# A change to a kernel

A Trainium2 kernel in raw Bass. Each change is traced through the code before it is run; then its result is given, and at the end why.

## The inputs

From the reference program:

~~~python
D_MODEL = 1024
BATCH = 1
SEQ = 1024
DEPTH = 1
PLE_DIM = 256
MLA_HEADS = 8
QK_NOPE = 64
QK_ROPE = 32
V_HEAD = 64
Q_LORA = 384
KV_LORA = 256
ROPE_THETA = 10000.0
Q_BLOCK = 128
SSM_WIDTH = 512
SSM_GROUP = 16
SSM_GROUPS = SSM_WIDTH // SSM_GROUP
SSM_STATE = 64
DT_MIN = 1e-3
DT_MAX = 1e-1
D_FF = 2816
LN_EPS = 1e-5
RMS_EPS = 1e-6
ALPHA = (2.0 * DEPTH) ** 0.25
BETA = (8.0 * DEPTH) ** -0.25
MLA_WIDTH = MLA_HEADS * V_HEAD
SPLIT_POINTS = (Q_LORA,
                Q_LORA + KV_LORA,
                Q_LORA + KV_LORA + QK_ROPE,
                Q_LORA + KV_LORA + QK_ROPE + SSM_WIDTH,
                Q_LORA + KV_LORA + QK_ROPE + SSM_WIDTH + D_MODEL)
IN_COLS = Q_LORA + KV_LORA + QK_ROPE + SSM_WIDTH + 2 * D_MODEL
_first_inputs = first_inputs
_narrow_inputs = first_inputs
CTX_LEN = 256
GRID_W = 64
N_MIXERS = 4
BRANCH_W = D_MODEL // 2
MIX_W = N_MIXERS * BRANCH_W
HEAD_DIM = 64
N_HEADS_A = BRANCH_W // HEAD_DIM
A_CONV = 4
RG_C = 8.0
B_CONV = 3
def setup_inputs(seed=0):
    out = dict(first_inputs(seed))
    for name, value in second_inputs(seed + 1).items():
        if name != "x":
            out[name + "_2"] = value
    return out
def setup_inputs(seed=0):
    import zlib
    import numpy as np
    out = dict(_drawn_inputs(seed))
    spreads = {}
    factors = {'ctx_2': 64.0,
     'c_ctx_2': 64.0,
     'mod_b_2': 8.0,
     'norm_g_2': 8.0,
     'a_wr_2': 64.0,
     'a_br_2': 64.0,
     'a_wi_2': 52.696,
     'a_bi_2': 64.0,
     'a_lam_2': 40.088,
     'b_conv_2': 3.737,
     'c_conv_2': 25.252,
     'c_ln_g_2': 200.0,
     'c_ln_b_2': 200.0,
     'c_pw_2': 7.765,
     'c_pw_b_2': 200.0,
     'd_w_2': 4.682,
     'd_b_2': 200.0,
     'd_scale_2': 31.169,
     'a_conv_2': 8.0}
    for name, (base, spread) in spreads.items():
        noise = np.random.default_rng([zlib.crc32(name.encode()), seed]).standard_normal(out[name].shape)
        drawn = base * np.exp(spread * noise) if base else spread * noise
        out[name] = __import__('jax').numpy.asarray(drawn.astype(out[name].dtype))
    for name, factor in factors.items():
        out[name] = (out[name] * factor).astype(out[name].dtype)
    return out
~~~

## The kernel

This version passes the check below. Parts that the changes do not touch are left out, as marked.

~~~python
import itertools
import numpy as np
import concourse.bass as bass
from concourse import mybir
from concourse.alu_op_type import AluOpType as ALU
F32 = mybir.dt.float32
F32R = mybir.dt.float32r
I32 = mybir.dt.int32
ACT = mybir.ActivationFunctionType
AX = mybir.AxisListType
ALPHA = 2.0 ** 0.25
LN_EPS = 1e-5
# ... lines 13 to 23 left out
class Signal:
    def __init__(self, sem, step):
        self.sem, self.step, self.n, self.at, self.strict = sem, step, 0, {}, False
    def inc(self, *event):
        self.n += self.step
        self.at[event] = self.n
        return self.sem, self.step
    def same(self, *event):
        self.at[event] = self.n
# ... lines 33 to 37 left out
    def wait_ge(self, *events):
        for sem, value in events:
            if value > self.seen.get(sem.name, 0):
                self.seen[sem.name] = value
                self.do.wait_ge(sem, value)
class Silent:
    def wait_ge(self, *a, **k):
        return self
# ... lines 46 to 50 left out
        self.n, self.at, self.ends, self.slot, self.before = n, 0, {}, {}, {}
# ... lines 52 to 56 left out
    def take(self, use, *ends):
        i = self.at % self.n
        self.at += 1
        self.slot[use], self.before[use] = i, self.ends.get(i, ())
        self.ends[i] = ends
        return i
# ... lines 63 to 68 left out
    def take(self):
        self.taken += 1
        return self.taken - 1
# ... lines 72 to 88 left out
def half(h):
    return slice(512 * h, 512 * h + 512)
# ... lines 91 to 95 left out
def build(nc, t, plan):
# ... lines 97 to 102 left out
    mm = signal("matmul_done", 1)
    ac = signal("activation_done", 1)
    ve = signal("vector_done", 1)
# ... lines 106 to 108 left out
    def dma(name):
        return signal("dma_" + name, 16)
# ... lines 111 to 123 left out
    XS = at("XS", 88, [128, 2, 8, 1024], F32R)
    XSf = at("XSf", 88, [128, 2, 8, 1024], F32)
# ... lines 126 to 194 left out
    RW = at("RW", 168, [128, 6, 1024], F32)
# ... lines 196 to 204 left out
    EPS = {LN_EPS: COLB[:, 312:313], RMS_EPS: COLB[:, 313:314]}
# ... lines 206 to 210 left out
    DX2, DC = scratch("DX2", (128, 8, 1024)), scratch("DC", (16, 128, 1024))
# ... lines 212 to 215 left out
    def blk(u, c, w=128):
        return WS[:, u % NSPLIT, 0, c:c + w], WS[:, u % NSPLIT, 1, c:c + w]
    def raw(u, c=0, w=1024):
        return RAW[:, u % NRAW, c:c + w]
    def loaded(u):
        return dma(f"unit{u % NRAW}")(u)
    def bank(*use):
        return PS[:, banks.slot.get(use, 0), :]
    def tmp(*use):
# ... lines 225 to 230 stand in the diff
        if name == "ln4":
            return SQ[k][:]
        return XSf[:, 0, k, half(h)]
    def var_bank(name, h):
        return bank(name, "var", h) if name in LNS else bank("sq", name, h)
    def out_part(p):
        return slice(0, 512) if p == 0 else slice(256 + 256 * p, 512 + 256 * p)
    def held_part(p):
        return HELD[:, 0, :] if p == 0 else HELD[:, 1, 256 * p - 256:256 * p]
# ... lines 240 to 265 left out
    def cat_use(row, h):
        name = ("za", "zb", "cp", "zd")[row // 4]
        return name, row % 4, h
    def cat_in(row, h):
        return stored(*cat_use(row, h))
    def tensor(e):
# ... lines 272 to 285 left out
        def release(u):
            w.left.add(u)
            mm.same("unit", u)
        def product8(u, h, use, tag, pair=xs_pair, beside=False, within=False):
# ... lines 290 to 292 left out
            for k in range(8):
                if within and k == 4:
                    hook()
                e.wait_ge(ac("xs", tag, k, h), ve("xs", tag, k, h))
# ... lines 297 to 413 left out
        def latents():
            us = {i: w.take() for i in (1, 2, 0, 3, 4, 5)}
            for n, (i, h) in enumerate(LATENTS):
# ... lines 417 to 421 left out
                for k in range(8):
                    if k == 4 and n in (0, 2):
                        hook()
                    e.wait_ge(ac("xs", "ln1", k, h), ve("xs", "ln1", k, h))
# ... lines 426 to 435 left out
        def u_rows():
            us = [w.take() for _ in range(4)]
            for p in range(2):
                rows = range(4 * p, 4 * p + 4)
                for s in rows:
                    banks.take(("ub", s), (ac, "uk", s))
                for j, u in enumerate(us):
                    e.wait_ge(w_hi(u), w_lo(u))
                    for k in (2 * j, 2 * j + 1):
                        for h in range(2):
                            e.wait_ge(ac("xs", "ln1", k, h), ve("xs", "ln1", k, h))
                    for s in rows:
# ... lines 448 to 450 left out
                        for q in range(2):
                            x = XS[:, :, 2 * j + q, :].rearrange("p a (n s) -> p a s n", s=8)
# ... lines 453 to 458 left out
        def taps(c):
            def pair(rows, d_, gp, q0, q1):
                tables = CA[(c + 1) % 2]
                return [(BB[rows, r, 16 * d_ + gp, :], tables[rows, d_, r, gp - 4 * c, q0:q1, :].rearrange("p q c -> p (q c)"))
                        for r in range(2)]
            for j2 in range(2):
# ... lines 465 to 469 left out
                for par, use in enumerate(uses):
                    rows, ps, items = slice(64 * par, 64 * par + 64), bank(*use)[0:16], []
                    for j in range(2):
                        gp, o = 4 * c + 2 * j2 + j, 256 * j
                        items += group(ps[:, o + 112:o + 240], pair(rows, 0, gp, 0, 8), last=False)
                        items += group(ps[:, o + 112:o + 128], pair(rows, 1, gp, 8, 9), first=False)
                        items += group(ps[:, o:o + 112], pair(rows, 1, gp, 1, 8))
# ... lines 477 to 531 left out
        def state_outputs():
            for g8 in range(4):
# ... lines 534 to 538 left out
                for par, use in enumerate(uses):
                    rows, items = slice(64 * par, 64 * par + 64), []
                    for j in range(4):
                        gp, pairs = 4 * g8 + j, []
                        for r in range(2):
                            pairs.append((S[rows, gp, r, :], CZ[g8][0][rows, r, j, :]))
                            pairs.append((S[rows, 16 + gp, r, :], CZ[g8][1][rows, r, j, :]))
# ... lines 546 to 611 left out
        def attention():
# ... lines 613 to 638 left out
            def heads_v(b, i):
# ... lines 640 to 646 left out
                for j in range(2):
                    rows = slice(256 * i + 128 * j, 256 * i + 128 * j + 128)
                    pairs = [((CKV[:, 0, k, rows], CKV[:, 1, k, rows]), blk(uv, 512 * k + 256 * b, 256)) for k in range(2)]
# ... lines 650 to 708 left out
            mm.same("att_end")
# ... lines 710 to 748 left out
        def embed():
# ... lines 750 to 752 left out
            for n, (m, h) in enumerate(EMBED):
                us = first if n < 12 else again
                up_ = us["ab"[m // 4]]
# ... lines 756 to 785 left out
        def first_planes():
# ... lines 787 to 789 left out
            for h in range(2):
                for i, (u, (name, sig, end)) in enumerate(zip(us, names)):
# ... lines 792 to 794 left out
                    for k in range(8):
                        if k == 4 and h == 0 and i < 2:
                            next(steps)
                        e.wait_ge(ac("xs", "h", k, h), ve("xs", "h", k, h))
# ... lines 799 to 804 left out
        def mixer():
# ... lines 806 to 825 left out
            for m in range(4):
                plane(m, ("zc", ac, "zc"))
        def c_norm():
# ... lines 829 to 831 left out
                e.wait_ge(ve("ones"), ve("cvs", 3, h), *banks.free(use))
                mms([(bank(*use), ones[:], HELD[:, h, :], True, True)]).then_inc(*mm.inc(*use))
            def squared(h):
                use = ("sq", "c", h)
                banks.take(use, (ac, "rs", "c", h))
                e.wait_ge(ve("cq", h, 3), *banks.free(use))
                mms([(bank(*use), ones[:], tmp("sq", "c", h, 0), True, True)]).then_inc(*mm.inc("sq", "c", h, 3))
            for h in range(2):
                mean(h)
            yield
# ... lines 842 to 848 stand in the diff
                for m in ms:
                    u = w.take()
                    for h in range(2):
                        use = ("ab", m, h)
                        banks.take(use, (ve, *use))
                        product8(u, h, use, "ab", beside=True)
                    release(u)
            side = c_norm()
            ab_pass((0, 5, 6, 7))
            for j in range(2):
# ... lines 859 to 883 left out
            for m in range(8):
                use = ("co", m, 0)
                banks.take(use, (ve, *use))
                product(us[m // 2], 512 * (m % 2), 4, XS[:, 0], XS[:, 1], 0, use, ac("cr", 3), ve("cr", 3))
# ... lines 888 to 905 left out
            for p in (1, 2):
                for m in range(4):
# ... lines 908 to 910 left out
                    mms(group3(bank(*use)[:, 0:256], [(blk(u, 512 * (m % 2) + 128 * k), (XS[:, 0, k, out_part(p)], XS[:, 1, k, out_part(p)]))
# ... lines 912 to 946 left out
    def scalar(e):
        d, w, side = e.do, Units(plan), iter(())
        def act(out, x, f, bias=0.0, scale=1.0):
            return d.activation(out, x, f, bias=bias, scale=scale)
# ... lines 951 to 960 left out
        def halves():
            while (n := w.next_half()) is not None:
# ... lines 963 to 965 left out
                act(WS[:, n % NSPLIT, 0, :], raw(n), ACT.Copy).then_inc(*w_hi.inc(n))
        def release(*us):
            w.left.update(us)
            halves()
# ... lines 970 to 978 left out
        def root(name, h, n, eps, var, end=None, width=512):
            use = ("rs", name, h)
            tmps.take(use, (ve, *(end or use)))
            e.wait_ge(var, ve("eps"), *tmps.free(use))
            act(tmp(*use)[:, 0:width], var_bank(name, h)[:, 0:width], ACT.Sqrt, bias=EPS[eps], scale=1.0 / n).then_inc(*ac.inc(*use))
        def norm(name, h, dead, to_xs=True):
# ... lines 985 to 992 left out
            root(name, h, 1024, LN_EPS, mm(name, "var", 7, h))
            yield
            for k in range(8 if to_xs else 0):
# ... lines 996 to 998 left out
                act(XS[:, 0, k, half(h)], X[:, k, half(h)], ACT.Identity, bias=col(name + "_b", k)).then_inc(
                    *ac.inc("xs", name, k, h))
# ... lines 1001 to 1003 left out
        def ffn(name, with_mod):
            nonlocal side
            mods = 0
            def up(fis):
                us = {fi: (w.take(), w.take()) for fi in fis}
                for h in range(2):
                    for fi in fis:
# ... lines 1011 to 1018 left out
                        act(HS[:, fi % NHS, 0, half(h)], tmp(*use2), ACT.Copy).then_inc(*ac.inc(name, "hs", fi, h))
                        if h:
                            release(*us[fi])
            def mod_unit(n):
                m, q = divmod(n, 4)
                w.left.add(w.take())
                if q == 3:
# ... lines 1026 to 1028 left out
                    act(HELD[0:4, m % 2, :], PS[0:4, 7, :], ACT.Copy).then_inc(*ac.inc("mod", m))
# ... lines 1030 to 1056 left out
            if not with_mod:
                for h in range(2):
                    for k in range(2):
                        e.wait_ge(dma("pe")("pe"))
                        act(pes(k, h)[0], HSf[:, 2 * k + h, 1, 0:512], ACT.Copy).then_inc(*ac.inc("pes", k, h))
        def latents():
            us = {i: w.take() for i in (1, 2, 0, 3, 4, 5)}
            def copy(n):
                i, h = LATENTS[n]
                e.wait_ge(mm("lat", i, h), mm("ln1", "dn", 4, 7, 1))
                act(LAT[:, i, half(h)], bank("lat", i, h), ACT.Copy).then_inc(*ac.inc("lat", i, h))
                if h:
                    release(us[i])
            def biased(h):
                for k in range(8):
                    x = X[:, k, half(h)]
                    e.wait_ge(ve("xs", "ln1", k, h), ac("xs", "ln1", k, h))
# ... lines 1074 to 1096 left out
            for h in range(2):
                root("kv", h, 256, RMS_EPS, mm("sq", "kv", h, 1), ("lat", "kv", 1, h))
# ... lines 1099 to 1103 left out
            root("q", 0, 384, RMS_EPS, mm("sq", "q", 0, 2), ("lat", "q", 2, 0))
# ... lines 1105 to 1107 left out
            root("q", 1, 384, RMS_EPS, mm("sq", "q", 1, 2), ("lat", "q", 2, 1))
        def u_rows():
            us = [w.take() for _ in range(4)]
            for s in range(8):
                e.wait_ge(mm("ub", 3, s), dma("lat")("q"))
                act(UK[:, :, s, :], bank("ub", s).rearrange("p (g c) -> p g c", c=16), ACT.Copy).then_inc(*ac.inc("uk", s))
            release(*us)
        def taps(c):
            for j2 in range(2):
                for par in range(2):
                    e.wait_ge(mm("tp", c, j2), dma(f"kmd{c % 2}")("st", c - 2, 7) if c > 1 else dma("spill_x")("x"))
                    act(TP[c % 2][:, 4 * j2 + par:4 * j2 + par + 3:2, :],
                        bank("tp", c, j2, par)[0:16].rearrange("p (g k) -> p g k", g=2)[:, :, 0:240],
                        ACT.Copy).then_inc(*ac.inc("tp", c, j2, par))
        def u_turn(g4):
            e.wait_ge(mm("ubt", g4), mm("tp", 3, 1), dma("ca1")("st", 3, 1))
            act(UB[:, 4 * g4:4 * g4 + 4, :], bank("ubt", g4).rearrange("p (g k) -> p g k", k=128), ACT.Copy).then_inc(
                *ac.inc("ubt", g4))
        def bt_turn(c):
            for i in range(2):
                e.wait_ge(mm("bt", c, i), mm("s", c - 2, 1) if c > 1 else mm("ubt", 7))
                act(BW[c % 2][:, 2 * i:2 * i + 2], bank("bt", c, i).rearrange("p (g r k) -> p g r k", r=2, k=128),
                    ACT.Copy).then_inc(*ac.inc("bt", c, i))
        def states(c):
            d_ = c // 4
            for i in range(2):
# ... lines 1134 to 1136 left out
                act(S[:, dg:dg + 2, :, 1 - d_:128 - d_], v[:, :, :, d_:127 + d_], ACT.Copy).then_inc(*ac.inc("s", c, i))
        def state_inputs():
# ... lines 1139 to 1154 left out
            for g8 in range(4):
                for par in range(2):
                    e.wait_ge(mm("zk", g8, 1))
                    act(z_part(g8, par), bank("zk", g8, par).rearrange("p (g s c) -> p g s c", s=8, c=16), ACT.Copy).then_inc(
# ... lines 1159 to 1166 left out
        def z_turns():
            for m in range(4):
                e.wait_ge(mm("zt", m, 0), mm("zs", 3))
                act(ZT[:, m, :].rearrange("p (k s) -> p s k", s=8)[:, 0:4, :],
                    bank("zt", m, 0).rearrange("p (s k) -> p s k", k=128), ACT.Copy).then_inc(*ac.inc("zt", m, 0))
                e.wait_ge(ac("zt", m, 0), ve("zt", m, 1))
                act(ZTH[:, m, :], ZT[:, m, :], ACT.Copy).then_inc(*ac.inc("zts", m))
# ... lines 1174 to 1197 left out
        def glu():
            root("cx", 0, 1024, RMS_EPS, mm("sq", "cx", 0, 7), width=256)
            for j in range(2):
                u = w.take()
                for m in (2 * j, 2 * j + 1):
                    for h in range(2):
# ... lines 1204 to 1208 left out
                        act(ZG[:, 0, m, half(h)], tmp(*use), ACT.Copy).then_inc(*ac.inc("zg", m, h))
# ... lines 1210 to 1220 left out
        def context():
            for ct in range(4):
                u = w.take()
                e.wait_ge(mm("vk", ct))
                act(VK[:, ct, 3:259], bank("vk", ct)[:, 0:256], ACT.Copy).then_inc(*ac.inc("vk", ct))
# ... lines 1226 to 1242 left out
            def split(name, dst, i0, n):
                for k in range(n):
# ... lines 1245 to 1247 left out
                    act(dst[:, 0, k, :], LR[i0 + k][:], ACT.Copy).then_inc(*ac.inc("c" + name, k))
# ... lines 1249 to 1255 left out
        def attention():
# ... lines 1257 to 1259 left out
            def q_out(hd, h):
# ... lines 1261 to 1266 left out
                act(x[0:64], PS[0:64, 6 + misc.slot.get(("hq", hd, h), 0), :], ACT.Copy).then_inc(*ac.inc("qa", hd, h))
# ... lines 1268 to 1270 left out
                act(QH[:, hd % 2, 0, half(h)], x, ACT.Copy).then_inc(*ac.inc("qh", hd, h))
                if h and hd in (2, 5, 7):
                    release(uq[(2, 5, 7).index(hd)])
            def k_out(hd, h):
# ... lines 1275 to 1277 left out
                if hd % 2:
                    e.wait_ge(ac("kf", p, h))
                    act(dst, KF[:, half(h)], ACT.Copy).then_inc(*ac.inc("kh", hd, h))
# ... lines 1281 to 1283 left out
                act(dst, ps[0:64], ACT.Copy).then_inc(*ac.inc("kh", hd, h))
                e.wait_ge(ve("kh", hd - 1, h) if hd else mm("yb", 7, 1))
                act(KF[:, half(h)], ps[64:128], ACT.Copy).then_inc(*ac.inc("kf", p, h))
                if h and hd == 6:
                    release(uk)
            def v_out(b, i):
                e.wait_ge(mm("hv", b, i), mm("val", 15) if b else mm("yb", 7, 1))
                act(VH[:, 2 * i:2 * i + 2, :, 0, :], values_bank(b, i).rearrange(
                    "p (n h d) -> p n h d", n=2, h=4), ACT.Copy).then_inc(*ac.inc("vh", b, i))
                if b and i == 3:
                    release(uv)
            def o_out(j):
# ... lines 1296 to 1299 left out
                act(OT[64 * (hd % 2):64 * (hd % 2) + 64, (hd // 2) % 2, 256 * qb:256 * qb + 256],
                    PS[0:64, 6 + misc.slot.get(("val", j), 0), 0:256], ACT.Copy).then_inc(*ac.inc("oc", j))
            def o_split(m, hs=(0, 1)):
                for h in hs:
# ... lines 1304 to 1308 left out
                    act(OTS[:, 0, m, half(h)], heads_out(m)[:, half(h)], ACT.Copy).then_inc(*ac.inc("ots", m, h))
            def turn_out(n):
                p, j, o = (n // 2) % 2, n // 2, 128 * (n % 2)
                for g in range(2):
# ... lines 1313 to 1317 left out
                    act(PT[:, p, 0, 4 * g:4 * g + 4, o:o + 128], PS[:, 4 + g, :].rearrange("p (k q) -> p k q", q=128),
                        ACT.Copy).then_inc(*ac.inc("pt", n, g))
# ... lines 1320 to 1333 left out
            for h in range(2):
                for q in range(2):
                    e.wait_ge(ve("kr0", h))
                    act(KH[64:128, q, 0, half(h)], LR[0][64:128, half(h)], ACT.Copy).then_inc(*ac.inc("kr", h, q))
            ac.same("kr")
# ... lines 1339 to 1366 left out
            ac.same("att_end")
            for i in range(NTMP):
                tmps.ends[i] = ((ac, "att_end"), (ve, "att_end"))
        def attention_rows():
            for j in range(4):
                u = w.take()
                for m in (2 * j, 2 * j + 1):
                    for h in range(2):
                        use = ("ya", m, h)
                        tmps.take(use, (ve, "xs", "mh", m, h), (ac, "xs", "mh", m, h))
                        e.wait_ge(ve("y", m, h))
                        act(MH[:, m, half(h)], tmp(*use), ACT.Copy).then_inc(*ac.inc("xs", "mh", m, h))
# ... lines 1379 to 1390 left out
        def h_part(k, h):
            use = ("hp", h, k)
            tmps.take(use, (ve, "xs", "h", k, h))
            e.wait_ge(ve("hy", k, h))
            act(XS[:, 0, k, half(h)], tmp(*use), ACT.Identity, bias=SHIFT[:, k, 0:1]).then_inc(*ac.inc("xs", "h", k, h))
# ... lines 1396 to 1404 left out
        def embed():
# ... lines 1406 to 1409 left out
            def scale_x(h):
                for k in range(8):
                    x, j = X[:, k, half(h)], 8 * LNS.index("ln3") + k
                    e.wait_ge(ac("xs", "ln3", k, h), ve("xs", "ln3", k, h), ve("ab"))
                    act(x, x, ACT.Identity, bias=AB[:, j:j + 1], scale=ALPHA).then_inc(*ac.inc("sx", k, h))
            def gate(n):
# ... lines 1416 to 1422 left out
                if n in (3, 11, 15):
                    w.left.add(us["ab"[m // 4]])
# ... lines 1425 to 1447 left out
            root("h", 0, 1024, RMS_EPS, mm("sq", "h", 0, 7))
# ... lines 1449 to 1483 left out
        def mixer():
            for ct in range(4):
                us = [w.take() for _ in range(3 if ct else 5)]
                def va_copy(h):
                    e.wait_ge(mm("va", ct, h), *va_free(ct))
                    act(VA[:, 3 + 512 * h:515 + 512 * h], bank("va", ct, h), ACT.Copy).then_inc(*ac.inc("va", ct, h))
                def first_taps():
                    for n in range(2):
                        e.wait_ge(ac("va", ct, 1), *([ve("y2", ct - 1)] if ct else spilled() + [ve("pad", "va")]))
                        act(XC[n][:], VA[:, 3 * n:3 * n + 1024], ACT.Copy, scale=col("a_conv", 16 * n + ct)).then_inc(
                            *ac.inc("xc0", n, ct))
                def dv_copy(h):
                    e.wait_ge(mm("dv", ct, h), *dv_free(ct))
                    act(DV[:, half(h)], bank("dv", ct, h), ACT.Copy).then_inc(*ac.inc("dv", ct, h))
# ... lines 1498 to 1502 left out
                def bc_copy(h):
# ... lines 1504 to 1506 left out
                    act(tmp(*use), bank(*use), ACT.Copy).then_inc(*ac.inc(*use))
# ... lines 1508 to 1525 left out
                else:
# ... lines 1527 to 1531 left out
                    root("h", 1, 1024, RMS_EPS, mm("sq", "h", 1, 7))
# ... lines 1533 to 1551 left out
                for h in range(2):
                    tmps.take(("bh", ct, h), (ve, "zbm", ct, h))
                release(w.take())
                gate_rows("zb", ct)
                gate_rows("za", ct)
                for h in range(2):
                    tmps.take(("dh", ct, h), (ve, "zdm", ct, h))
                gate_rows("zd", ct)
            for m in range(4):
                u = w.take()
# ... lines 1562 to 1568 stand in the diff
                    use = ("sq", "c", h, k)
                    tmps.take(use, (ve, "cq", h, k) if k else (mm, "sq", "c", h, 3))
# ... lines 1571 to 1602 stand in the diff
                    hook()
                    hook()
                    release(u)
            side = c_norm()
            ab_pass((0, 5, 6, 7))
            for j in range(2):
                u = w.take()
                for m in (2 * j, 2 * j + 1):
                    for h in range(2):
                        to_cat(("cp", m, h))
                release(u)
            ab_pass((1, 2))
            for k in range(4):
                e.wait_ge(dma("sg")("sg"), mm("cp", 3, 1))
                act(AC[:, 0, k, :], ACf[:, 1, k, :], ACT.Copy).then_inc(*ac.inc("ac", k))
# ... lines 1618 to 1620 left out
            for k in range(4):
                e.wait_ge(dma("rows2")("rows"))
                act(XS[:, 0, k, :], XSf[:, 1, k, :], ACT.Copy).then_inc(*ac.inc("cr", k))
# ... lines 1624 to 1637 left out
            for m in range(4, 8):
                square(m, 1, ve, "sqs", max(m, 5) - 4, 1, cols=half(1))
                if m == 4:
                    root("out", 0, 1024, RMS_EPS, mm("sq", "out", 0, 7))
# ... lines 1642 to 1644 left out
            for p in (1, 2):
                for m in range(4):
                    square(m, p, *((ve, "sqs", 4 + m, p) if m < 3 else (mm, "sq", "out", p, 7)))
                    if p == 2 and m == 1:
                        root("out", 1, 1024, RMS_EPS, mm("sq", "out", 1, 7), width=256)
            root("out", 2, 1024, RMS_EPS, mm("sq", "out", 2, 7), width=256)
        for h in range(2):
            for k in range(8):
# ... lines 1653 to 1656 left out
                act(XS[:, 0, k, half(h)], X[:, k, half(h)], ACT.Copy).then_inc(*ac.inc("xs", "x", k, h))
# ... lines 1658 to 1662 left out
        act(CHI, cvec, ACT.Copy).then_inc(*ac.inc("cvs"))
# ... lines 1664 to 1676 left out
    def vector(e):
# ... lines 1678 to 1703 left out
        def release(*us):
            w.left.update(us)
            halves()
        def low(out, x, x_hi):
            return tt(out, x, x_hi.bitcast(F32), ALU.subtract)
# ... lines 1709 to 1719 left out
        def norm(name, h, src, ready, to_xs=True):
# ... lines 1721 to 1737 left out
            def part(k):
                e.wait_ge(ac("xs", name, k, h))
                stt(XS[:, 1, k, half(h)], X[:, k, half(h)], col(name + "_b", k), XS[:, 0, k, half(h)].bitcast(F32),
                    ALU.add, ALU.subtract).then_inc(*ve.inc("xs", name, k, h))
            for k in range(8):
                x = X[:, k, half(h)]
                e.wait_ge(ve("rs", name, h), ac(name, "sq", 7, h))
                scaled = stt(x, x, col(name + "_g", k), s, ALU.mult, ALU.mult)
                if to_xs:
                    scaled.then_inc(*ve.inc(name, "y", k, h))
# ... lines 1748 to 1751 left out
                else:
                    scaled.then_inc(*ve.inc(name, "y0", k, h))
# ... lines 1754 to 1756 left out
        def scale_x(name, hs=(0, 1)):
            j = 8 * LNS.index(name)
            for h in hs:
                for k in range(8):
                    x = X[:, k, half(h)]
                    e.wait_ge(ve(*x_at[k, h]), ve("xs", name, k, h), ve("ab"))
                    ts(x, x, ALPHA, AB[:, j + k:j + k + 1], ALU.mult, ALU.add).then_inc(*ve.inc("sx", name, k, h))
                    x_at[k, h] = ("sx", name, k, h)
        def scale_first():
            for h in range(2):
                for k in range(8):
                    x = X[:, k, half(h)]
                    e.wait_ge(ve("xs", "x", k, h))
# ... lines 1770 to 1778 left out
        def ffn(name, with_mod, scale, held):
# ... lines 1780 to 1783 left out
            def up(fis):
                us = {fi: (w.take(), w.take()) for fi in fis}
                for h in range(2):
                    for fi in fis:
# ... lines 1788 to 1793 left out
                        low(HS[:, fi % NHS, 1, half(h)], tmp(*use2), HS[:, fi % NHS, 0, half(h)]).then_inc(*ve.inc(name, "hs", fi, h))
# ... lines 1795 to 1845 left out
        def latents():
# ... lines 1847 to 1875 left out
            ve.same("ssm_end")
# ... lines 1877 to 1889 left out
        def output_powers(c):
# ... lines 1891 to 1898 left out
            ve.same("ca", c)
        def input_powers(c2):
# ... lines 1901 to 1907 left out
            ve.same("bt", c2)
# ... lines 1909 to 1941 left out
        def ssm_steps():
# ... lines 1943 to 2001 left out
            e.wait_ge(ve("ln1", "y", 7, 1), ve("xs", "ln1", 7, 1))
# ... lines 2003 to 2158 left out
        def state_outputs(us):
# ... lines 2160 to 2165 left out
            for m in range(4):
# ... lines 2167 to 2170 left out
                low(ZTL[:, m, :], ZT[:, m, :], ZTH[:, m, :]).then_inc(*ve.inc("zts", m))
            release(us[15])
        def rope_k(h):
            rope = LR[0]
            e.wait_ge(dma("cs0")("cs"), dma("lr0")("lr"), ve("cxy", 7))
# ... lines 2176 to 2182 left out
        def glu():
# ... lines 2184 to 2187 left out
            for j in range(2):
                u = w.take()
                for m in (2 * j, 2 * j + 1):
                    for h in range(2):
# ... lines 2192 to 2195 left out
                        low(ZG[:, 1, m, half(h)], x, ZG[:, 0, m, half(h)]).then_inc(*ve.inc("zg", m, h))
# ... lines 2197 to 2206 left out
        def context():
# ... lines 2208 to 2210 left out
            for ct in range(4):
                u = w.take()
                for n in range(2):
# ... lines 2214 to 2220 left out
                    ve.same("kx", n, ct)
# ... lines 2222 to 2234 left out
            def split(name, dst, i0, n):
                for k in range(n):
                    e.wait_ge(ac("c" + name, k), *([ve("cq", 0)] if name == "q" and k == 2 else ()))
                    low(dst[:, 1, k, :], LR[i0 + k][:], dst[:, 0, k, :]).then_inc(*ve.inc("c" + name, k))
# ... lines 2239 to 2251 left out
            ve.same("hst")
            ssm_rows(3)
            split("q", CQ, 3, 3)
        def attention():
# ... lines 2256 to 2258 left out
            def q_out(hd, h):
                x = HELD[:, h, :]
                e.wait_ge(mm("hq", hd, h), dma("cs")("cs"))
# ... lines 2262 to 2268 left out
                low(QH[:, hd % 2, 1, half(h)], x, QH[:, hd % 2, 0, half(h)]).then_inc(*ve.inc("qh", hd, h))
                if h and hd in (2, 5, 7):
                    release(uq[(2, 5, 7).index(hd)])
            def k_out(hd, h):
                src = KF[:, half(h)] if hd % 2 else PS[0:64, 6 + misc.slot.get(("hk", hd // 2, h), 0), :]
                e.wait_ge(ac("kh", hd, h))
                low(KH[0:64, hd % 2, 1, half(h)], src, KH[0:64, hd % 2, 0, half(h)]).then_inc(*ve.inc("kh", hd, h))
                if h and hd == 6:
                    release(uk)
            def v_out(b, i):
                e.wait_ge(ac("vh", b, i))
                low(VH[:, 2 * i:2 * i + 2, :, 1, :], values_bank(b, i).rearrange(
# ... lines 2281 to 2305 left out
            def turn_out(n):
                p, o = (n // 2) % 2, 128 * (n % 2)
                for g in range(2):
                    e.wait_ge(ac("pt", n, g))
                    low(PT[:, p, 1, 4 * g:4 * g + 4, o:o + 128], PS[:, 4 + g, :].rearrange("p (k q) -> p k q", q=128),
                        PT[:, p, 0, 4 * g:4 * g + 4, o:o + 128]).then_inc(*ve.inc("pt", n, g))
            def o_split(m, hs=(0, 1)):
                for h in hs:
                    e.wait_ge(ac("ots", m, h))
                    low(OTS[:, 1, m, half(h)], heads_out(m)[:, half(h)], OTS[:, 0, m, half(h)]).then_inc(*ve.inc("ots", m, h))
            for h in range(2):
                k_out(0, h)
            for h in range(2):
                for q in range(2):
                    e.wait_ge(ac("kr", h, q))
                    low(KH[64:128, q, 1, half(h)], LR[0][64:128, half(h)], KH[64:128, q, 0, half(h)]).then_inc(*ve.inc("kr", h, q))
            ve.same("kr")
# ... lines 2323 to 2351 left out
            ve.same("att_end")
        def attention_rows():
            for j in range(4):
                u = w.take()
                for m in (2 * j, 2 * j + 1):
                    for h in range(2):
# ... lines 2358 to 2362 left out
                        e.wait_ge(ac("xs", "mh", m, h))
                        low(ML[:, m, half(h)], x, MH[:, m, half(h)]).then_inc(*ve.inc("xs", "mh", m, h))
# ... lines 2365 to 2390 left out
        def h_rows(h):
            def part(k):
                e.wait_ge(ac("xs", "h", k, h))
                stt(XS[:, 1, k, half(h)], tmp("hp", h, k), SHIFT[:, k, 0:1], XS[:, 0, k, half(h)].bitcast(F32),
                    ALU.add, ALU.subtract).then_inc(*ve.inc("xs", "h", k, h))
# ... lines 2396 to 2406 left out
        def embed():
# ... lines 2408 to 2410 left out
            def low_rows(h):
                for k in range(2):
                    hi, lo = pes(k, h)
                    e.wait_ge(ac("pes", k, h))
                    low(lo, HSf[:, 2 * k + h, 1, 0:512], hi).then_inc(*ve.inc("pes", k, h))
            def x_now(k, h):
                return ve("pe", k, h)
            def add(n):
# ... lines 2419 to 2427 left out
                if n in (3, 11, 15):
                    w.left.add(us["ab"[m // 4]])
# ... lines 2430 to 2474 left out
        def pool_rows(ct):
            own, hw_, cw = DV[:].rearrange("p (r c) -> p r c", c=64), 1 << ct, 64 + (2 << ct)
            def rows(q, a, b):
                return D[(q - 1) % 2][:].rearrange("p (r c) -> p r c", c=64)[:, 8 + a:8 + b, :]
            for q in range(ct):
                s, lo_ = 1 << q, 1 - (2 << q)
                if q:
                    e.wait_ge(ve("pr", ct, q - 1), *[po("pad", ct, j) for j in range(min(ct, 2))])
                    tt(rows(q + 1, lo_, 16 - s), rows(q, lo_, 16 - s), rows(q, lo_ + s, 16), ALU.add).then_inc(*ve.inc("prm", ct, q))
                    d.tensor_copy(rows(q + 1, 16 - s, 16), rows(q, 16 - s, 16)).then_inc(*ve.inc("pr", ct, q))
                else:
                    e.wait_ge(ac("dv", ct, 1), ve("pl", ct - 1))
                    tt(rows(1, 0, 15), own[:, 0:15, :], own[:, 1:16, :], ALU.add).then_inc(*ve.inc("prm", ct, 0))
                    d.tensor_copy(rows(1, -1, 0), own[:, 0:1, :]).then_inc(*ve.inc("pra", ct, 0))
                    d.tensor_copy(rows(1, 15, 16), own[:, 15:16, :]).then_inc(*ve.inc("pr", ct, 0))
# ... lines 2490 to 2494 left out
            if ct:
                tt(mid, rows(ct, -hw_, 16 - hw_), rows(ct, 0, 16), ALU.add).then_inc(*ve.inc("pc", ct, -1))
# ... lines 2497 to 2529 left out
        def mixer():
            for ct in range(4):
# ... lines 2532 to 2538 left out
                for n in range(2):
# ... lines 2540 to 2544 left out
                    ve.same("xc", n, ct)
# ... lines 2546 to 2552 left out
                def convolve(n):
                    for j in itertools.islice(taps, n):
# ... lines 2555 to 2561 left out
                        if j == 30:
                            ve.same("cv", ct)
                def b_taps():
                    for h in range(2):
# ... lines 2566 to 2572 left out
                        ve.same("bh", ct, h)
# ... lines 2574 to 2601 left out
                for h in range(2):
                    e.wait_ge(mm("dw", ct, h), *tmps.free(("dh", ct, h)))
                    ts(tmp("dh", ct, h), bank("dw", ct, h), col("d_b", ct), col("d_scale", ct), ALU.add, ALU.mult).then_inc(
                        *ve.inc("dw", ct, h))
                convolve(6)
                gate_rows("zd", ct, lambda h: ve("dw", ct, h), lambda h: tmp("dh", ct, h))
                convolve(31)
                if ct:
                    for h in range(2):
                        s = HELD[:, h, :]
# ... lines 2612 to 2618 stand in the diff
                ts(HELD[:, h, :], bank("cm", h), 1.0 / 512, None, ALU.mult).then_inc(*ve.inc("cm", h))
            def center(h):
                for k in range(4):
                    x = CV[:, k, half(h)]
                    e.wait_ge(ve("cm", h))
                    tt(x, x, HELD[:, h, :], ALU.subtract).then_inc(*ve.inc("cc", h, k))
            def sum_squares(h):
                s = tmp("sq", "c", h, 0)
                for k in range(1, 4):
                    e.wait_ge(ac("sq", "c", h, 0), ac("sq", "c", h, k), *([ve("cq", h, k - 1)] if k > 1 else ()))
                    tt(s, s, tmp("sq", "c", h, k), ALU.add).then_inc(*ve.inc("cq", h, k))
# ... lines 2630 to 2634 left out
                    e.wait_ge(ve("rs", "c", h), ac("sq", "c", h, 3))
                    stt(x, x, col("c_ln_g", k), HELD[:, h, :], ALU.mult, ALU.mult).then_inc(*ve.inc("cy", h, k))
            def split(h):
                for k in range(4):
                    e.wait_ge(ac("csh", h, k))
                    low(CVL[:, k, half(h)], CV[:, k, half(h)], CVH[:, k, half(h)]).then_inc(*ve.inc("csl", h, k))
            for h in range(2):
                mean(h)
            yield
# ... lines 2644 to 2652 stand in the diff
                split(h)
                yield
# ... lines 2655 to 2665 stand in the diff
                e.wait_ge(mm(*use), ve(*x_in[m, h]) if (m, h) in x_in else dma(f"x2{m}")("x"))
                stt(x, bank(*use), GATE[:, m, 0:1], x, ALU.mult, ALU.add).then_inc(*ve.inc(*use))
                x_in[m, h] = use
            def ab_pass(ms):
                for m in ms:
                    u = w.take()
                    for h in range(2):
                        hook()
                        gated_add(("ab", m, h))
# ... lines 2675 to 2677 left out
            for j in range(2):
                u = w.take()
                for m in (2 * j, 2 * j + 1):
                    for h in range(2):
                        e.wait_ge(mm("cp", m, h), ac("zc", 3, 1), *tmps.free(("cp", m, h)))
# ... lines 2683 to 2686 left out
            for k in range(4):
                e.wait_ge(ac("ac", k))
                low(AC[:, 1, k, :], ACf[:, 1, k, :], AC[:, 0, k, :]).then_inc(*ve.inc("ac", k))
# ... lines 2690 to 2696 left out
            for k in range(4):
                e.wait_ge(ac("cr", k))
                low(XS[:, 1, k, :], XSf[:, 1, k, :], XS[:, 0, k, :]).then_inc(*ve.inc("cr", k))
# ... lines 2700 to 2742 left out
            ve.same("sqs", 3, 2)
# ... lines 2744 to 2758 left out
        d.memset(EPS[LN_EPS], LN_EPS).then_inc(*ve.inc("eps0"))
        d.memset(EPS[RMS_EPS], RMS_EPS).then_inc(*ve.inc("eps"))
        for h in range(2):
            for k in range(8):
# ... lines 2763 to 2765 left out
                e.wait_ge(ac("xs", "x", k, h), dma(f"x{h}{k // 2}")("x"))
                low(XS[:, 1, k, half(h)], X[:, k, half(h)], XS[:, 0, k, half(h)]).then_inc(*ve.inc("xs", "x", k, h))
# ... lines 2768 to 2770 left out
        low(CLO, cvec, CHI).then_inc(*ve.inc("cvs"))
        e.wait_ge(dma("const")("cols"))
        ts(AB, col("ln1_b", 0, 32), ALPHA, None, ALU.mult).then_inc(*ve.inc("ab"))
# ... lines 2774 to 2794 left out
    def sync(e):
# ... lines 2796 to 2807 left out
        def store_cat(row, h, done):
            use = cat_use(row, h)
            e.wait_ge(done)
            d.dma_start(DC[row, :, half(h)], tmp(*use)).then_inc(*dma(f"cat{tmps.slot.get(use, 0)}").inc("cat", *use))
# ... lines 2812 to 2903 left out
        d.dma_start(CS0[64:128, :], t["rope"]).then_inc(*dma("cs0").inc("cs"))
# ... lines 2905 to 2922 left out
        d.dma_start(CS[64:128, :], t["rope"]).then_inc(*dma("cs").inc("cs"))
# ... lines 2924 to 2954 left out
        for ct in range(4):
# ... lines 2956 to 2958 left out
            if ct == 0:
                for q in range(4):
                    e.wait_ge(ac("ln4", "y", 2 * q + 1, 1))
                    d.dma_start(DX2[:, 2 * q:2 * q + 2, :], X[:, 2 * q:2 * q + 2, :]).then_inc(*dma(f"spill4{q}").inc("x2"))
            for row, name, n in ((4 + ct, "zbm", 7), (ct, "zam", 8), (12 + ct, "zdm", 9)):
                loads(232 + 10 * ct + n)
                for h in range(2):
                    store_cat(row, h, ve(name, ct, h))
            loads(242 + 10 * ct)
# ... lines 2968 to 2975 stand in the diff
        loads(277)
        for m in range(4):
            for h in range(2):
                store_cat(8 + m, h, ve("cp", m, h))
            if m % 2:
                loads(278 + m // 2)
        loads(282)
# ... lines 2983 to 2989 stand in the diff
        d.dma_start(XSf[:, 1, 0:4, :], DC[8:12].rearrange("k p n -> p k n")).then_inc(*dma("rows2").inc("rows"))
        loads(290)
        for p in range(3):
            for k in (1, 3, 5, 7):
                e.wait_ge(ve("fin", k, p))
                d.dma_start(t["out"].rearrange("k p n -> p k n")[:, k - 1:k + 1, out_part(p)], X[:, k - 1:k + 1, out_part(p)]).then_inc(
                    *dma(f"out{p}{k}").inc("out"))
        e.wait_ge(*[dma(f"out{p}{k}")("out") for p in range(3) for k in (1, 3, 5, 7)])
    engines = (tensor, vector, scalar, gpsimd, sync)
# ... lines 2999 to 3054 left out
def pack(i):
# ... lines 3056 to 3094 left out
    va, za, bb, bc, bv, zb, ca, cg, zc, dv, zd = slot
    for ct in range(4):
        w += [(v[ct], "split") for v in (va, dv, cg, ca, bc, bv, bb, zb, za, zd)]
    w += [(u, "split") for u in zc]
    cpw = by_m(i["c_pw_2"][0])
    wo = i["w_out_2"][0]
    ab, d4, c4 = by_m(wo[:1024]), by_m(wo[1536:]), by_m(wo[1024:1536])
    w += [(ab[m], "split") for m in (0, 5, 6, 7)]
    w += [(np.concatenate([cpw[2 * j], cpw[2 * j + 1]], axis=1), "split") for j in range(2)]
    w += [(ab[m], "split") for m in (1, 2, 3, 4)]
# ... lines 3105 to 3176 left out
~~~

## The check

Each version is built for the chip and then run in the instruction-level simulator with its race detector on. The run must end, and the outputs must be finite and agree with the reference within bounds. A version can fail by a data race, a semaphore race, a deadlock, NaN or inf, wrong values, a read of memory that it has not written, or a refusal by the build. The simulator fills memory that was never written with NaN and refuses most reads of bytes that still belong to an earlier tile.

## Change 1, to the kernel above

~~~diff
--- before.py
+++ after.py
@@ -225,6 +225,8 @@
         return TMP[:, tmps.slot.get(use, 0), :]
     def xs_pair(k, h):
         return XS[:, 0, k, half(h)], XS[:, 1, k, half(h)]
+    def ab_row(k, h):
+        return RW[:, k, half(h)] if k < 6 else XSf[:, 1, k, half(h)]
     def mh_pair(k, h):
         return MH[:, k, half(h)], ML[:, k, half(h)]
     def squares(name, k, h):
@@ -842,7 +844,6 @@
             for h in range(2):
                 yield
                 squared(h)
-                yield
         def outputs():
             nonlocal side
             def ab_pass(ms):
@@ -1562,7 +1563,13 @@
                 for h in range(2):
                     e.wait_ge(mm("zc", m, h), ve("y2", 3), ve("y3", 3), ve("zam", 3, 1))
                     act(ZC[:, m, half(h)], bank("zc", m, h), ACT.Silu).then_inc(*ac.inc("zc", m, h))
+                    if m == 3:
+                        cat_rows(h)
                 release(u)
+        def cat_rows(h):
+            for k in range(8):
+                e.wait_ge(dma("rw")("rw"), mm("zc", 3, h), *([dma("rows0")("rows", h)] if k > 5 else ()))
+                act(XS[:, 0, k, half(h)], ab_row(k, h), ACT.Copy).then_inc(*ac.inc("xs", "ab", k, h))
         def c_norm():
             def squared(h):
                 for k in range(4):
@@ -1571,32 +1578,25 @@
                     e.wait_ge(ve("cc", h, k), *tmps.free(use))
                     act(tmp(*use), CV[:, k, half(h)], ACT.Square).then_inc(*ac.inc(*use))
             def scaled(h):
-                root("c", h, 512, LN_EPS, mm("sq", "c", h, 3))
                 for k in range(4):
                     x = CV[:, k, half(h)]
                     e.wait_ge(ve("cy", h, k))
                     act(x, x, ACT.Silu, bias=col("c_ln_b", k)).then_inc(*ac.inc("cs", h, k))
                 for k in range(4):
-                    e.wait_ge(ac("cs", h, k), ve("xs", "ab", 5, 0))
+                    e.wait_ge(ac("cs", h, k), ve("xs", "ab", 5, 1))
                     act(CVH[:, k, half(h)], CV[:, k, half(h)], ACT.Copy).then_inc(*ac.inc("csh", h, k))
             squared(0)
-            for _ in range(3):
-                yield
+            yield
+            yield
             squared(1)
-            scaled(0)
-            for _ in range(2):
-                yield
-            scaled(1)
-            yield
+            for h in range(2):
+                root("c", h, 512, LN_EPS, mm("sq", "c", h, 3))
+                yield
+            for h in range(2):
+                scaled(h)
+                yield
         def outputs():
             nonlocal side
-            for k in range(8):
-                if k < 6:
-                    e.wait_ge(dma("rw")("rw"), mm("zc", 3, 1))
-                else:
-                    e.wait_ge(dma("rows0")("rows"))
-                act(XS[:, 0, k, :], RW[:, k, :] if k < 6 else XSf[:, 1, k, :], ACT.Copy).then_inc(*ac.inc("xs", "ab", k, 0))
-                ac.same("xs", "ab", k, 1)
             def ab_pass(ms):
                 for m in ms:
                     u = w.take()
@@ -2612,7 +2612,14 @@
                         e.wait_ge(ve("cv", ct), ve("cvs", ct - 1, h) if ct > 1 else ve("ln4", "y0", 7, h))
                         tt(s, s if ct > 1 else CV[:, 0, half(h)], CV[:, ct, half(h)], ALU.add).then_inc(*ve.inc("cvs", ct, h))
             for m in range(4):
-                release(w.take())
+                u = w.take()
+                if m < 3:
+                    release(u)
+            for h in range(2):
+                for k in range(8):
+                    e.wait_ge(ac("xs", "ab", k, h))
+                    low(XS[:, 1, k, half(h)], ab_row(k, h), XS[:, 0, k, half(h)]).then_inc(*ve.inc("xs", "ab", k, h))
+            release(u)
         def c_norm():
             def mean(h):
                 e.wait_ge(mm("cm", h))
@@ -2644,9 +2651,10 @@
             for h in range(2):
                 center(h)
             yield
+            sum_squares(0)
+            yield
+            sum_squares(1)
             for h in range(2):
-                sum_squares(h)
-                yield
                 scale(h)
                 yield
             for h in range(2):
@@ -2655,11 +2663,6 @@
         def outputs():
             nonlocal side
             x_in = {}
-            for k in range(8):
-                x = RW[:, k, :] if k < 6 else XSf[:, 1, k, :]
-                e.wait_ge(ac("xs", "ab", k, 0))
-                low(XS[:, 1, k, :], x, XS[:, 0, k, :]).then_inc(*ve.inc("xs", "ab", k, 0))
-                ve.same("xs", "ab", k, 1)
             def gated_add(use):
                 _, m, h = use
                 x = X[:, m, half(h)]
@@ -2968,8 +2971,10 @@
         e.wait_ge(*[cat_in(row, h) for row in range(6) for h in range(2)], ve("bh", 3, 1), mm("dw", 3, 1), ve("pl", 3))
         d.dma_start(RW[:], DC[0:6].rearrange("k p n -> p k n")).then_inc(*dma("rw").inc("rw"))
         loads(275)
-        e.wait_ge(*[cat_in(row, h) for row in (6, 7) for h in range(2)], mm("zc", 3, 1))
-        d.dma_start(XSf[:, 1, 6:8, :], DC[6:8].rearrange("k p n -> p k n")).then_inc(*dma("rows0").inc("rows"))
+        for h in range(2):
+            e.wait_ge(cat_in(6, h), cat_in(7, h), mm("zc", 3, h))
+            d.dma_start(XSf[:, 1, 6:8, half(h)], DC[6:8].rearrange("k p n -> p k n")[:, :, half(h)]).then_inc(
+                *dma("rows0").inc("rows", h))
         e.wait_ge(ve("cv", 3), ve("xc", 1, 3), ve("zam", 3, 1), *spilled())
         for k in (0, 5, 6, 7):
             x_back(k)
@@ -2983,7 +2988,7 @@
         e.wait_ge(ve("cp", 3, 1))
         for k in (1, 2, 3, 4):
             x_back(k)
-        e.wait_ge(*[cat_in(12 + k, h) for k in range(4) for h in range(2)], ac("xs", "ab", 5, 0), ve("xs", "ab", 5, 0))
+        e.wait_ge(*[cat_in(12 + k, h) for k in range(4) for h in range(2)], ac("xs", "ab", 5, 1), ve("xs", "ab", 5, 1))
         d.dma_start(ACf[:, 1], DC[12:16].rearrange("k p n -> p k n")).then_inc(*dma("sg").inc("sg"))
         loads(286)
         e.wait_ge(*[cat_in(8 + k, h) for k in range(4) for h in range(2)], mm("ab", 4, 1))
~~~

### Trace

Step 1. The hunks, in order.
- Builder: new `ab_row(k, h)`, a half-width view of `RW` for k < 6 and of `XSf[:, 1, k]` for k = 6, 7.
- Tensor `c_norm`: the `yield` after `squared(h)` is dropped.
- Scalar `mixer`: at m = 3, `cat_rows(h)` runs after each `zc` half. It copies eight rows into `XS[:, 0, k, half(h)]` and increments `ac("xs","ab",k,h)`.
- Scalar `c_norm`: `root` leaves `scaled`, yields move, and the CVH wait becomes `ve("xs","ab",5,1)`. The full-width copies in `outputs` go.
- Vector `mixer`: low halves per h, with `release(u)` of the last zc unit after them.
- Vector `c_norm`: `sum_squares` for both halves comes before `scale`. The old low loop in `outputs` goes.
- Sync: the `rows0` load splits into two DMAs, events `("rows", 0)` and `("rows", 1)`, both on semaphore `dma_rows0`. The ACf wait becomes `5, 1`.

Step 2. New names. `ab_row` uses `RW` and `XSf`, both defined earlier in `build`. `cat_rows` is defined in `scalar` beside `mixer` and called only when `mixer` runs. Events `("xs","ab",k,h)` now exist for both h by `inc`, replacing the `same`. Tensor asks `ac("xs", tag, k, h), ve("xs", tag, k, h)`, so each is found. Operands are SBUF to SBUF, [128, 512], with dtypes as before.

Step 3. Is half 0 of XS overwritten while still being read? `cat_rows(0)` waits `mm("zc", 3, h)` with h = 0. The last plane runs h = 0, then h = 1, and the h = 1 products use `xs_pair(k, 1)`, columns 512 to 1023. The Trainium skill's TensorE page says matmuls complete in program order, so that event covers all earlier readers of half 0. The rows0 DMA into `XSf[:, 1, 6:8, half(h)]` has the same wait. The vector low into `XS[:, 1, k, half(h)]` waits `ac("xs","ab",k,h)`, which lies behind it. No overlap.

Step 4. Low for k = 6, 7: `low(XS[:, 1, k, half(h)], ab_row(k, h), XS[:, 0, k, half(h)])` writes exactly over its input, element for element. The scalar copy that reads the same bytes has finished by the `ac` wait. That holds.

Step 5. RW reuse. The ACf DMA waits `ac("xs","ab",5,1)` and `ve("xs","ab",5,1)`. Scalar runs h = 0 k 0..7, then h = 1 k 0..5, so 5,1 is its last RW read; vector likewise. Both waits were moved, and so was CVH's. CVL's writer is vector itself, after its own lows and `ac("csh", h, k)`. These are covered.

Step 6. Does the later release starve the loads? Scalar stands in `cat_rows(0)` needing rows0, behind `loads(275)`. Counting units back from `loads(290)` as the total: 4 zc, 4 ab, 2 cp, 4 ab, four paired units each for d4 and c4, then two of each again, gives 26 from zc onward. That puts zc at 264 to 267 and makes 274 the last unit wanted there. Scalar has released through 266. With NSPLIT 5 and NRAW 3, unit 274 needs unit 266 released. The bodies of `loads` and `Units` are left out, so this rests on the inferred numbering, but no cycle shows.

Step 7. The other sync waits there: `mm("zc", 3, 1)` comes from tensor, which needs no rows0 for it. `mm("zc",3,0)` is likewise free of it. The rw DMA is issued before both, so k = 0..5 proceed. No deadlock from this.

Step 8. c_norm by hooks, eight of them across the first `ab_pass`.
- Tensor: 1 means, 3 `squared(0)`, 4 `squared(1)`.
- Scalar: 1 `squared(0)`, 3 `squared(1)` and root 0, 4 root 1, 5 `scaled(0)`, 6 `scaled(1)`.
- Vector: 1 means, 2 centers, 3 `sum_squares(0)`, 4 `sum_squares(1)` then `scale(0)`, 5 `scale(1)`, 6 and 7 splits.

Could scalar's root 0 at hook 3 hang? It waits `mm("sq","c",0,3)`, from tensor hook 3, which waits `ve("cq",0,3)`, from vector hook 3, which waits scalar's `squared(0)` from hook 1. Vector hook 3 stands behind the second gated add, which needs only tensor's second product. Root 1 needs vector's `sum_squares(1)`, placed ahead of `scale(0)`. No cycle.

Step 9. TMP order on scalar: four squares, four squares, rs 0, rs 1, the same sequence as before, so ring slots do not move. If rs 0 lands on a slot of `squared(1)`, its end is `cq` or `mm("sq","c",1,3)`, both reached without scalar. HELD: `scale` overwrites `HELD[:, h]`, read by `center(h)`. `sum_squares(h)` in between waits on `ac("sq","c",h,k)`, which waited `ve("cc",h,k)`. That closes.

Step 10. The split load. Sync issues
`e.wait_ge(cat_in(6, h), cat_in(7, h), mm("zc", 3, h))` and the DMA `.then_inc(*dma("rows0").inc("rows", h))`. `inc` adds 16 each time: event 0 is value 16, event 1 is value 32. Scalar in `cat_rows(0)` at k = 6 waits `dma("rows0")("rows", 0)`, rows0 ≥ 16. What keeps the second DMA from counting towards that 16? Its issue waits only cat rows 6 and 7 at h = 1 and `mm("zc", 3, 1)`. None depends on the first DMA's completion or on scalar passing its wait: the zc product of half 1 follows half 0 on tensor without reading rows0, and the cat stores are older. When sync is delayed by the rw wait or `loads(275)`, both `mm` events may already hold and the two DMAs go back to back.

Step 11. Does queue order help? The skill's DMA page says no: completion is not FIFO per issuing engine, each of up to 16 engines posts its own increment, and two DMAs in flight on one semaphore can let an earlier threshold pass before the earlier data lands. It asks for one semaphore per in-flight slot. The printed code elsewhere names one per DMA, as in `dma(f"out{p}{k}")` and `dma(f"x{h}{k // 2}")`. Lines 33 to 37 of `Signal` are left out, but a threshold of 32 for event 0 would not follow from the printed `inc`. So the wait at 16 can be met by a mixture of increments, and scalar may read `XSf[:, 1, 6, half(0)]` before it lands.

Step 12. Weighing. Buffer reuse, hook order and release order hold on the printed lines. The one open fault is the intermediate wait on `dma_rows0` with two unordered DMAs incrementing it. A detector that checks which increments can satisfy a wait should report it as a semaphore race, ahead of any wrong value. The remaining doubt is whether the detector treats two DMAs of one queue as ordered. Forecast: it fails with a semaphore race.

Verdict before the run: it fails with a semaphore race (chance of passing: 17 in 100).

### Result

The version failed with a semaphore race.

~~~text
SemaphoreRace: SP (I-1073) increments semaphore 188:dma_rows0 from 16 to 32 and is not ordered after Activation (I-20419)'s wait for it >= 16, which can be met by SP (I-1070) (incremented it to 16) and also by this update: on hardware the wait may pass after either.
~~~

## Trying a fix

Steps 10 and 11 found it: I-1070 is the half-0 load (16), I-1073 the half-1 load (32), I-20419 the wait in `cat_rows(0)`. The second load must follow the increments counted by that wait; a wait on `("rows", 0)` before it needs no new semaphore.

~~~diff
--- before.py
+++ after.py
@@ -2973,5 +2973,5 @@
         loads(275)
         for h in range(2):
-            e.wait_ge(cat_in(6, h), cat_in(7, h), mm("zc", 3, h))
+            e.wait_ge(cat_in(6, h), cat_in(7, h), mm("zc", 3, h), *([dma("rows0")("rows", 0)] if h else ()))
             d.dma_start(XSf[:, 1, 6:8, half(h)], DC[6:8].rearrange("k p n -> p k n")[:, :, half(h)]).then_inc(
                 *dma("rows0").inc("rows", h))
~~~

Sync now passes `dma_rows0` >= 16 before it issues the half-1 load, so the update to 32 comes after every increment that the wait in `cat_rows(0)` counts. The event is recorded in the loop's first turn, and the first DMA lands without scalar's help, so no cycle appears. No semaphore or memory is added. The remaining risk is another fault in the reordered `c_norm` that this message hid. Chance of passing: 86 in 100.

The patched version passed the check.

The run confirms that the fault is gone under the check; the patched version was not run on a chip. The race is cured at the cost of more order than needed: the two loads no longer overlap, and sync waits between them. "The second load must follow the increments" is too narrow: following scalar's wait, or a semaphore of its own, would also do. `c_norm` passed only within the whole version.

## Why change 1 failed

The rule, of which the message names one half: an increment that a wait did not count, and that could meet it in place of one that it counted, must be ordered after that wait, or after the increments that it counted. Before the change a single DMA fed the semaphore, so no later increment existed. A chip would be exposed too: the Trainium skill's DMA page reports stale reads on trn2 from this pattern. No chip run of this kernel is shown.

The trace in hindsight. The forecast was right. Steps 10 and 11 decided it, and the message confirms both of their values.

Step 11 is false in "elsewhere names one per DMA": `dma(f"unit{u % NRAW}")` and `dma(f"cat{tmps.slot.get(use, 0)}")` are one per slot, used by several DMAs. The finding does not depend on it. Step 8 is false in "needs only tensor's second product": `gated_add` for `("ab", 0, 1)` runs after the add for `("ab", 0, 0)`, which waits for `dma(f"x2{m}")("x")`, a load that sync likely issues in `x_back`, after the two rows DMAs.

The result answers step 12's doubt: that SP issued both DMAs did not keep the detector from reporting the race. Step 6's unit numbers were inferred, with `loads` and `Units` left out, and step 8 took tensor's hook positions partly from left-out lines. The patched version, with the same hooks and releases and one more wait on sync, passed, so no deadlock appeared there.

To carry over. When one DMA is split in two and a consumer waits for the first part alone, check that the second part's increment is ordered after that wait or after the increments that it counts, or that each part has its own semaphore.
